# A change to a kernel

A Trainium2 kernel in raw Bass. Each change is traced through the code before it is run; then its result is given, and at the end why.

## The inputs

From the reference program:

~~~python
D_MODEL = 1024
BATCH = 1
SEQ = 512
DEPTH = 1
N_HEADS_A = 8
HEAD_DIM_A = 64
ROT_DIM = HEAD_DIM_A // 4
ROPE_THETA = 500000.0
N_HEADS_IDX = 8
HEAD_DIM_IDX = 64
TOPK_MAX = 256
Q_BLOCK = 128
N_HEADS_R = 4
HEAD_DIM_RK = 128
HEAD_DIM_RV = 256
RET_CHUNK = 128
RET_THETA = 10000.0
D_FF = 2816
NORM_EPS = 1e-6
NEG = -1e30
SPLIT_SIZES = (
    N_HEADS_A * HEAD_DIM_A,
    N_HEADS_A * HEAD_DIM_A,
    N_HEADS_A * HEAD_DIM_A,
    N_HEADS_IDX * HEAD_DIM_IDX,
    HEAD_DIM_IDX,
    N_HEADS_IDX,
    N_HEADS_R * HEAD_DIM_RK,
    N_HEADS_R * HEAD_DIM_RK,
    N_HEADS_R * HEAD_DIM_RV,
    N_HEADS_R * HEAD_DIM_RV,
    D_MODEL,
    D_MODEL,
)
D_IN = sum(SPLIT_SIZES)
D_MIX = D_MODEL
NSA_HEADS = 8
NSA_KV_GROUPS = 2
NSA_HEAD_DIM = 64
NSA_HPG = NSA_HEADS // NSA_KV_GROUPS
CMP_BLOCK = 32
CMP_STRIDE = 16
CMP_HIDDEN = 256
SLC_BLOCK = 64
SLC_TOPK = 8
WINDOW = 512
FORCE_SCORE = 1e4
GLA_HEADS = 4
GLA_DK = 64
GLA_DV = 128
GLA_GATE_RANK = 16
GLA_TAU = 16.0
def setup_inputs(seed=0):
    out = dict(first_inputs(seed))
    for name, value in second_inputs(seed + 1).items():
        if name != "x":
            out[name + "_2"] = value
    return out
def setup_inputs(seed=0):
    import zlib
    import numpy as np
    out = dict(_drawn_inputs(seed))
    spreads = {}
    factors = {'b_ada': 4.107,
     'norm1_w': 7.286,
     'gn_w': 8.0,
     'norm2_w': 7.428,
     'nsa_q_norm_2': 8.0,
     'nsa_k_norm_2': 8.0,
     'cmp_pos_k_2': 8.0,
     'cmp_pos_v_2': 2.724,
     'gla_b_gate_2': 2.895,
     'conv_b_2': 4.06,
     'gla_out_norm_2': 2.957}
    for name, (base, spread) in spreads.items():
        noise = np.random.default_rng([zlib.crc32(name.encode()), seed]).standard_normal(out[name].shape)
        drawn = base * np.exp(spread * noise) if base else spread * noise
        out[name] = __import__('jax').numpy.asarray(drawn.astype(out[name].dtype))
    for name, factor in factors.items():
        out[name] = (out[name] * factor).astype(out[name].dtype)
    return out
~~~

## The kernel

This version passes the check below. Parts that the changes do not touch are left out, as marked.

~~~python
import numpy as np
import concourse.bass as bass
from concourse import mybir
from contextlib import ExitStack
S, D, P, T = 512, 1024, 128, 4
FF = 2816
NEG = -1e30
GONE = -3e38
def const_columns():
    f = np.float32
    p = np.arange(P)
    tri = np.where(p[None, :] <= p[:, None], 0.0, NEG)
# ... lines 13 to 16 left out
    kdec = np.exp(log_g[None, :] * (P - 1.0 - p[:, None]))
    same = (p[:, None] // 64) == (p[None, :] // 64)
    upto = (same & (p[:, None] <= p[None, :])).astype(f)
    after = (same & (p[:, None] > p[None, :])).astype(f)
# ... lines 21 to 51 left out
    def block(key, w, rows, cols, kt=2, first=0, among=None, start=0):
# ... lines 53 to 97 left out
    def mark(self, *events):
        self.n += 1
        for ev in events:
            assert self.known or ev not in self.at, ev
            assert not self.known or self.at[ev] == self.n, ev
            self.at[ev] = self.n
        return self.sem, 1
    def of(self, event):
        return self.sem, (self.at[event] if self.known else 1)
# ... lines 107 to 113 left out
    def wait_ge(self, sem, value):
        if value > self.seen.get(sem.name, 0):
            self.seen[sem.name] = value
            self.eng.wait_ge(sem, value)
# ... lines 118 to 123 left out
class Weave:
    def __init__(self, ticks, begin):
        self.ticks, self.begin, self.k, self.due, self.sides = ticks, begin, 0, [], []
    def steps(self, name):
        while self.k < len(self.ticks) and self.ticks[self.k][0] == name:
            self.begin(self.k)
            yield self.ticks[self.k][1]
            self.k += 1
            self.run(self.k)
            for entry in list(self.sides):
                if self.k % entry[1] == 0 and next(entry[0], "end") == "end":
                    self.sides.remove(entry)
# ... lines 136 to 139 left out
    def after(self, n, f):
        self.due.append((self.k + n, f))
    def beside(self, side, every=1):
        self.sides.append([side, every])
# ... lines 144 to 152 left out
def schedule(chunks):
    place = {(c[0], c[1]): i for i, c in enumerate(chunks)}
    ticks = []
    def tok(key, nj):
        ticks.extend((key, (j, t), place[key, j], t == T - 1) for j in range(nj) for t in range(T))
    def tile(name, keys, nj, lead=4):
        parts = [(n, j) for n in range(len(keys)) for j in range(nj)]
        order = [(t, p) for half in (parts[:2], parts[2:]) for t in (0, 1) for p in half] + [(2, p) for p in parts[:lead]]
        for i, p in enumerate(parts):
            order.append((3, p))
            order += [(2, q) for q in parts[lead + i:lead + i + 1]]
        ticks.extend((name, (t, n, j), place[keys[n], j], t == T - 1) for t, (n, j) in order)
    def up(prefix):
        ticks.extend((prefix, (0, a, c), place[f"{prefix}0", c], a > 0) for a in (0, 256) for c in range(4))
        ticks.extend((prefix, (j, 0, c), place[f"{prefix}{j}", c], True) for j in range(1, 11) for c in range(4))
    def down(key):
        ticks.extend((key, (None, k), place[key, k], True) for k in range(16))
        ticks.extend((key, (t, k), place[key, k], t == T - 1) for t in range(T) for k in range(16, 22))
    for k in range(8):
# ... lines 172 to 178 stand in the diff
    for key in "ga1 gb0".split():
        tok(key, 4)
# ... lines 181 to 184 left out
    for key in ("rp1", "wo0", "wo1"):
# ... lines 186 to 202 left out
    avail, at, slot, before = [(v, None) for v in range(NH)], NP, {}, {}
# ... lines 204 to 240 left out
def program(nc, x_in, cst_in, prm_in, bc_in, brow_in, wst, out):
    f32, f32r = mybir.dt.float32, mybir.dt.float32r
    ALU, ACT, AX = mybir.AluOpType, mybir.ActivationFunctionType, mybir.AxisListType
    MUL, ADD, SUB, MAX, MIN = ALU.mult, ALU.add, ALU.subtract, ALU.max, ALU.min
# ... lines 245 to 247 left out
    place, ticks, hi_at, done_at, load_at, slot, before = schedule(chunks)
# ... lines 249 to 252 left out
    with ctx:
# ... lines 254 to 266 left out
        BC = sb("BC", [P, D])
        G = sb("G", [P, D])
# ... lines 269 to 272 left out
        ST = sb("ST", [P, 640])
# ... lines 274 to 276 left out
        XF = X[:, :, :].rearrange("p t d -> p (t d)")
        AFF = AF[:, :, :].rearrange("p a s -> p (a s)")
        ACCF = ACC[:, :, :].rearrange("p t d -> p (t d)")
        bank = [ctx.enter_context(nc.psum_tensor(f"bank{i}", [P, 512], f32)) for i in range(8)]
        dense, small = Count(sem("s_dense")), Count(sem("s_small"))
# ... lines 282 to 288 left out
        s_cst, s_cst2, s_prm, s_bc, s_out = (sem(n) for n in ("s_cst", "s_cst2", "s_prm", "s_bc", "s_out"))
# ... lines 290 to 292 left out
        def C(name, a=0, n=None):
            o, w = CO[name]
            return CST[:, o + a:o + (w if n is None else a + n)]
# ... lines 296 to 300 left out
        def tok(t):
            return slice(t * P, (t + 1) * P)
# ... lines 303 to 330 left out
        iqT = XF[:, 0:2048].rearrange("p (j s) -> p j s", j=4)
        ikT = XF[:, 2048:2560]
        MASK = {1: XF[:, 3456:3712], 2: XF[:, 3072:3456], 3: XF[:, 2560:3072]}
        TM = [A(11264 + 512 * i, 512) for i in range(4)]
        IK = [A(13312 + 128 * i, 128) for i in range(4)]
        IW = ST[:, 24:56].rearrange("p (t h) -> p t h", t=4)
        RL = [G[:, 512 * i:512 * i + 512] for i in range(2)]
        qrT = A(0, 2048).rearrange("p (h s) -> p h s", h=4)
        krT = A(2048, 2048).rearrange("p (h s) -> p h s", h=4)
        krd = A(4096, 2048).rearrange("p (t c) -> p t c", t=4)
        Y = A(6144, 4096).rearrange("p (t c) -> p t c", t=4)
        RS = A(10240, 1024).rearrange("p (h e) -> p h e", h=4)
        TA, TX = [A(11264 + 512 * i, 512) for i in range(3)], A(12800, 512)
        qaT = AF[:, 0:4, :]
        kaT = XF[:, 0:2048].rearrange("p (j s) -> p j s", j=4)
# ... lines 346 to 352 stand in the diff
        TG = [A(512 * i, 512) for i in range(4)]
        sga = A(0, 4096).rearrange("p (t c) -> p t c", t=4)
# ... lines 355 to 396 left out
        KEYS = {"kw": (AFF[:, 0:512], AFF[:, 512:1024], AFF[:, 1024:2048], kwT, W("gk", 128, 64)),
# ... lines 398 to 407 left out
        def tensor_program(e, on):
# ... lines 409 to 422 left out
            def turn(b, srcs, ready, event):
                on.wait_ge(*ready)
                claim(b)
                for j, s in enumerate(srcs):
                    x = tr(bank[b][:, j * P:(j + 1) * P], s)
                x.then_inc(*small.mark(event))
            def H(k, t):
# ... lines 430 to 432 left out
            def tokens(name, nk, n, lhs, ready, freed, each=lambda t: None):
                per = chunks[place[name, 0]][4]
                for j, t in w.steps(name):
                    i = place[name, j]
                    h, l = split_weights(i)
                    on.wait_ge(*w_lo.of(i))
                    if j == 0:
                        on.wait_ge(*ready(t))
                        claim(t)
                    for q in range(per):
                        k = per * j + q
                        x = mm3(bank[t][:, 0:n], lhs(k, t), (h[:, q, :], l[:, q, :]), k == 0, k == nk - 1)
                    events = [(name, t)] * (k == nk - 1) + [("used", i)] * (t == T - 1)
                    if events:
                        x.then_inc(*dense.mark(*events))
                    if k == nk - 1:
                        free[t] = freed(t)
                        each(t)
            def by_tile(name, keys, nk, lhs, ready, freed, each=lambda t: None, nb=4):
                for t, n, j in w.steps(name):
                    i, b = place[keys[n], j], (t * len(keys) + n) % nb
                    h, l = split_weights(i)
                    on.wait_ge(*w_lo.of(i))
                    if j == 0:
                        on.wait_ge(*ready(t))
                        claim(b)
                    for q in range(2):
                        k = 2 * j + q
                        x = mm3(bank[b][:, :], lhs(k, t), (h[:, q, :], l[:, q, :]), k == 0, k == nk - 1)
                    events = [(name, t, n)] * (k == nk - 1) + [("used", i)] * (t == T - 1)
                    if events:
                        x.then_inc(*dense.mark(*events))
                    if k == nk - 1:
                        free[b] = freed(t, n)
                        if n == len(keys) - 1:
                            each(t)
# ... lines 469 to 483 left out
            def norm_turn(tag, t):
                xn, _ = norm_rows(tag, t)
                on.wait_ge(*dve.of((tag, "rows", t)))
                for n, b in enumerate(norm_banks(tag, t)):
# ... lines 488 to 490 left out
                    x.then_inc(*small.mark((tag, "turned", t, n)))
# ... lines 492 to 509 left out
            def turn_heads(name, t, b, src, ready, n=4):
                turn(b, [src[:, tok(j)] for j in range(n)], ready, ("turn", name, t))
                free[b] = act.of((name, "T", t))
            for k, t in w.steps("iq"):
                i = place["iq", k // 2] if t < T else place["ik", 0]
# ... lines 515 to 519 left out
                if t < T:
                    x = mm3(bank[t][:, :], H(k, t), (h[:, k % 2, :], l[:, k % 2, :]), k == 0, k == 7)
                    events = [("iq", t)] * (k == 7) + [("used", i)] * (t == T - 1 and k % 2 == 1)
                    if events:
# ... lines 524 to 530 stand in the diff
                        x.then_inc(*dense.mark(("ik",), ("used", i)))
                        free[T] = act.of(("ik",))
                    if k + 2 < 8:
                        modulation(k + 2)
            def turn_ik():
                on.wait_ge(*act.of(("ik",)))
                claim(6)
                for t in range(T):
# ... lines 539 to 550 stand in the diff
                for i in (1, 2, 3):
# ... lines 552 to 558 stand in the diff
                            r = slice(64 * j, 64 * j + 64)
                            x = mm(bank[4 + j][:, 0:n], iqT[r, hp, tok(i)], ikT[r, 0:n], True, True)
                            x.then_inc(*small.mark(("index", i, 2 * hp + j)))
# ... lines 562 to 575 stand in the diff
            def retention():
                for t in range(T):
                    for hp in (0, 1):
                        hs, p = (2 * hp, 2 * hp + 1), 2 * t + hp
                        on.wait_ge(*act.of(("kr", "T", t)))
                        on.wait_ge(*act.of(("qr", "T", t)))
                        claim(4)
                        for i, h in enumerate(hs):
                            x = mm(bank[4][:, tok(i)], krT[:, h, tok(t)], qrT[:, h, tok(t)], True, True)
                        x.then_inc(*small.mark(("inner", t, hp)))
                        free[4] = dve.of(("inner", t, hp))
                        yield
                        yield
                        on.wait_ge(*dve.of(("inner", t, hp)))
                        on.wait_ge(*act.of((f"vr{hp}", t)))
                        if t:
                            on.wait_ge(*dve.of(("qd", t, hp)))
                            on.wait_ge(*dve.of(("state", t - 1, hs[1])))
                        claim(7)
                        for i, h in enumerate(hs):
                            o = bank[7][:, 256 * i:256 * i + 256]
                            x = mm(o, INR[p % 2][:, tok(i)], Y[:, t, 256 * h:256 * h + 256], True, t == 0)
                            if t:
                                x = mm(o, QD[p % 2][:, tok(i)], RS[:, h, :], False, True)
# ... lines 600 to 606 stand in the diff
                            x.then_inc(*small.mark(("update", t, hp)))
                            free[5] = dve.of(("state", t, hs[1]))
                        yield
                        yield
                        if hp:
# ... lines 612 to 619 stand in the diff
                n = len(a.units)
                def turn_part(u, j):
                    i, p = a.units[u][0], 2 * u + j
                    b, src = a.tbanks[p % len(a.tbanks)], a.scr[p % len(a.scr)]
                    turn(b, [src[:, tok(kb)] for kb in range(i + 1)], dve.of((a.tag, "scaled", p)), (a.tag, "turned", p))
# ... lines 625 to 749 left out
            def turn_full(t, i):
                src = T0[t]
# ... lines 752 to 759 left out
            def turn_gl():
# ... lines 761 to 764 left out
                x.then_inc(*small.mark(("gl", "turn")))
# ... lines 766 to 771 left out
            def compressed():
# ... lines 773 to 817 left out
                on.wait_ge(*dve.of(("ck", "two")))
# ... lines 819 to 845 left out
            def decays():
# ... lines 847 to 857 left out
                for t in range(T):
# ... lines 859 to 861 left out
                    on.wait_ge(s_cst2, 16)
                    claim(4)
                    mm(bank[4][:, 0:256], C("upto"), l, True, True).then_inc(*small.mark(("upto", t)))
                    free[4] = act.of(("e2", t))
                    claim(5)
                    mm(bank[5][:, 0:256], C("after"), l, True, True).then_inc(*small.mark(("after", t)))
# ... lines 868 to 962 left out
        def scalar_program(e, on):
# ... lines 964 to 973 left out
            def norm_root(tag, t, *ready):
# ... lines 975 to 977 left out
                if prev >= 0:
                    on.wait_ge(*small.of((tag, "turned", prev, 1)))
                ss = ST[:, 16 + t:17 + t]
                e.activation(xn, X[:, t, :], ACT.Square, scale=1.0 / 32, accum_out=ss).then_inc(*act.mark((tag, "mean", t)))
            def norm_gain(tag, t, used=None):
                full, prev = norm_full(tag, t)
                gain, shift = GAIN[tag]
                on.wait_ge(*small.of((tag, "turned", t, 0)))
# ... lines 986 to 998 left out
            def heads_out(name, t, b, dst):
                on.wait_ge(*small.of(("turn", name, t)))
                n = dst.shape[1]
                e.activation(dst[:, :, tok(t)], bank[b][:, 0:n * P].rearrange("p (j q) -> p j q", j=n), ACT.Copy).then_inc(*act.mark((name, "T", t)))
# ... lines 1003 to 1005 left out
            def rows_out(t):
                on.wait_ge(*small.of(("n1", "turned", t, 0)))
                e.activation(AF[:, 0:4, tok(t)], bank[norm_banks("n1", t)[0]][:, :].rearrange("p (j q) -> p j q", j=4), ACT.Copy).then_inc(
                    *act.mark(("n1", "gained", t)))
            def features(k):
# ... lines 1011 to 1016 left out
                e.activation(FUL[k % 2], AF[:, k, :], ACT.Identity, scale=gain, bias=shift).then_inc(*act.mark())
                e.activation(Hh[:, k, :], AF[:, k, :], ACT.Identity, scale=gain, bias=shift).then_inc(*act.mark(("n1", "high", k)))
# ... lines 1019 to 1023 left out
            split_high(place["ik", 0])
            split_high(place["iq", 0])
            features(0)
            for k, t in w.steps("iq"):
                if t == 1 and k < 7:
                    features(k + 1)
# ... lines 1030 to 1036 stand in the diff
            on.wait_ge(s_prm, 32)
            def ik_rows():
                on.wait_ge(*small.of(("ikrows",)))
                for t in range(T):
                    e.activation(IK[t][:, 0:72], bank[6][:, 72 * t:72 * t + 72], ACT.Copy).then_inc(*act.mark(("ikrows", t)))
            w.after(1, ik_rows)
            def index():
                for _ in range(12):
                    yield
                for i in (1, 2, 3):
                    n = (i + 1) * P
                    for h in range(8):
                        m = 8 * (i - 1) + h
                        on.wait_ge(*small.of(("index", i, h)))
                        if m >= 2:
# ... lines 1052 to 1075 stand in the diff
                        w.finish()
                    on.wait_ge(*dense.of(("va", t)))
                    on.wait_ge(*small.of(("update", 2, 1)))
                    e.activation(va[:, t, :], bank[t][:, :], ACT.Copy).then_inc(*act.mark(("va", t)))
            w.settle()
            def attention(a, extra=None):
                n = len(a.units)
                def exps(u):
                    i = a.units[u][0]
                    for p in (2 * u, 2 * u + 1):
                        sc, q = a.scr[p % len(a.scr)][:, 0:(i + 1) * P], p % 8
                        on.wait_ge(*dve.of((a.tag, "max", p)))
                        e.activation(sc, sc, ACT.Exp, scale=-1.0, bias=LEAST[:, q:q + 1], accum_out=SUMS[:, q:q + 1]).then_inc(*act.mark((a.tag, "exp", p)))
                def turn_part(u, j):
                    p, m = 2 * u + j, (a.units[u][0] + 1) * P
                    on.wait_ge(*small.of((a.tag, "turned", p)))
# ... lines 1092 to 1109 left out
            for n in (0, 1):
                for t, _, j in w.steps(f"gr{n}"):
                    if j == 3:
# ... lines 1113 to 1115 left out
                        e.activation(TG[t], bank[t % 2][:, :], ACT.Tanh, scale=0.5).then_inc(*act.mark(("tanh", n, t)))
# ... lines 1117 to 1125 left out
            for key, n, dst in (("ga1", 1, sga), ("gb0", 0, sgb)):
                for j, t in w.steps(key):
                    if j == 3:
                        on.wait_ge(*dense.of((key, t)))
                        e.activation(dst[:, t, 512 * n:512 * n + 512], bank[t][:, :], ACT.Sigmoid).then_inc(*act.mark((key, t)))
            def pair_high(name, t, n, b, k0, used):
                on.wait_ge(*small.of((name, "turn", t, n)))
# ... lines 1133 to 1197 left out
            def after_dn(t):
                def root():
# ... lines 1200 to 1203 left out
                    e.activation(xn, X[:, t, :], ACT.Square, scale=1.0 / 32, accum_out=ss).then_inc(*act.mark(("last", "mean", t)))
# ... lines 1205 to 1208 left out
            def keys_square(name, e_key):
# ... lines 1210 to 1212 left out
                e.activation(sq, kb, ACT.Square, scale=0.125).then_inc(*act.mark((name, "square")))
                def out_(u):
                    on.wait_ge(*small.of((name, "turn", u)))
# ... lines 1216 to 1233 left out
            def compressed():
# ... lines 1235 to 1244 left out
                for i in range(T):
                    on.wait_ge(*dve.of(("cmax", i)))
                    e.activation(PC[i % 2], PC[i % 2], ACT.Exp, scale=0.125).then_inc(*act.mark(("cexp", i)))
# ... lines 1248 to 1265 left out
            def decays():
# ... lines 1267 to 1275 left out
                on.wait_ge(*small.of(("full", "turn", T - 1, 1)))
                on.wait_ge(*small.of(("comp", 3)))
                for t in range(T):
                    yield
                    on.wait_ge(*small.of(("half", t)))
                    e.activation(dec[:, :, 2 * t:2 * t + 2], bank[5][:, 256:260].rearrange("p (j c) -> p j c", j=2), ACT.Exp, scale=1.0 / 16).then_inc(*act.mark(("dec", t)))
                    e.activation(E1[:, t, :], bank[4][:, 0:256], ACT.Exp, scale=1.0 / 16).then_inc(*act.mark())
                    e.activation(E2[:, t, :], bank[4][:, 0:256], ACT.Exp, scale=-1.0 / 16).then_inc(*act.mark(("e2", t)))
                    e.activation(kd[:, t, :], bank[5][:, 0:256], ACT.Exp, scale=1.0 / 16).then_inc(*act.mark(("kd", t)))
            w.beside(decays())
            for t, _, j in w.steps("2nq"):
                if j == 3:
                    on.wait_ge(*dense.of(("2nq", t, 0)))
                    on.wait_ge(*small.of(("gl", "turn")))
                    e.activation(TN[t], bank[t % 2][:, :], ACT.Copy).then_inc(*act.mark(("2nq", t)))
                    on.wait_ge(*act.now())
                    e.activation(SQ[t], TN[t], ACT.Square, scale=0.125).then_inc(*act.mark(("nq", "square", t)))
# ... lines 1293 to 1308 left out
            def linear():
# ... lines 1310 to 1313 left out
                for t in range(T):
# ... lines 1315 to 1323 left out
                    for par in (0, 1):
                        e.activation(t4[:, :, par, :], bank[(7, 5)[par]][:, 0:256].rearrange("p (j v) -> p j v", j=2), ACT.Square, scale=P ** -0.5).then_inc(*act.mark(("lsq", t, par)))
# ... lines 1326 to 1350 left out
            for j, a, c in w.steps("2up"):
# ... lines 1352 to 1355 left out
                if c == 3 and (j or a):
                    cw = W("cw").rearrange("p (w c) -> p w c", w=3)
                    for m in (0, 1):
                        for half in (0, 1):
# ... lines 1360 to 1364 left out
                            e.activation(CV[y], bank[m + 2 * half][:, :], ACT.Identity, scale=cw[:, 2, ch:ch + 1], bias=W("cb", ch, 1)).then_inc(*act.mark(("2up", "tap", ch)))
# ... lines 1366 to 1370 left out
        def vector_program(e, on):
            def consume(i):
                key, k, n = chunks[i][0], chunks[i][1], width(i)
                if key.startswith("ada"):
# ... lines 1375 to 1378 left out
                    e.scalar_tensor_tensor(out=acc, in0=raw[:, i % NR, 0:n], scalar=SC[:, k:k + 1], in1=acc, op0=MUL, op1=ADD).then_inc(*dve.mark(("sum", i)))
                    return
                on.wait_ge(*w_hi.of(i))
                e.tensor_tensor(LO[slot[i]][:, 0:n], raw[:, i % NR, 0:n], HI[slot[i]][:, 0:n].bitcast(f32), SUB).then_inc(*w_lo.mark(i))
# ... lines 1383 to 1389 left out
            def tt(o, a, b, op, *events):
                return e.tensor_tensor(o, a, b, op).then_inc(*dve.mark(*events))
            def ts(o, a, s1, s2, op0, op1, *events):
                x = e.tensor_scalar(o, a, s1, None, op0) if s2 is None else e.tensor_scalar(o, a, s1, s2, op0, op1)
                return x.then_inc(*dve.mark(*events))
            def stt(o, a, s, b, op0, op1, *events):
                return e.scalar_tensor_tensor(out=o, in0=a, scalar=s, in1=b, op0=op0, op1=op1).then_inc(*dve.mark(*events))
            def fold(o, a, op, *events):
                return e.tensor_reduce(o, a, axis=AX.X, op=op).then_inc(*dve.mark(*events))
            def copy(o, a, *events):
                return e.tensor_copy(o, a).then_inc(*dve.mark(*events))
            def recip(o, a, *events):
                return e.reciprocal(o, a).then_inc(*dve.mark(*events))
            def own():
                on.wait_ge(*dve.now())
# ... lines 1405 to 1409 left out
            def norm_gain(tag, t):
                full, prev = norm_full(tag, t)
                gain, shift = GAIN[tag]
                dst = full[:, 512:1024].rearrange("p (j q) -> p j q", j=4)
                on.wait_ge(*small.of((tag, "turned", t, 1)))
# ... lines 1415 to 1444 left out
            def rows_out(t):
                on.wait_ge(*small.of(("n1", "turned", t, 1)))
# ... lines 1447 to 1476 left out
            def rope(buf, heads, c, s, *events):
                p = buf.shape[0]
                tmp = RT[rt[0] % 2]
# ... lines 1480 to 1482 left out
                on.wait_ge(s_cst2, 16)
# ... lines 1484 to 1490 left out
            for k, t in w.steps("iq"):
# ... lines 1492 to 1498 left out
                if k == 7 and t < T:
                    on.wait_ge(*act.of(("iq", t)))
                    rope(TM[t].rearrange("p (h d) -> p h d", h=8), 8, *CA(t), ("iq", "roped", t))
            on.wait_ge(s_prm, 32)
            def ik_rows(t):
                on.wait_ge(*act.of(("ikrows", t)))
                ts(IW[:, t, :], IK[t][:, 64:72], 8 ** -0.5, None, MUL, None)
# ... lines 1506 to 1517 stand in the diff
                for i in (1, 2, 3):
                    n, acc = (i + 1) * P, MASK[i]
                    for h in range(8):
# ... lines 1521 to 1523 left out
                        if h == 0:
                            ts(acc, RL[m % 2][:, 0:n], wt, None, MUL, None, ("score", m))
                        else:
# ... lines 1527 to 1538 stand in the diff
                        m8 = (ST[:, 8:16], ST[:, 56:64])[r % 2]
                        own()
                        e.max(m8, acc).then_inc(*dve.mark())
# ... lines 1542 to 1555 stand in the diff
                tt(r2[:, :, 0:64], v[:, :, 64:128], C("sr", P * t, 64).unsqueeze(1).broadcast_to([P, 4, 64]), MUL)
# ... lines 1557 to 1572 stand in the diff
            w.settle()
            def retention():
                on.wait_ge(s_bc, 16)
                for t in range(T):
                    for hp in (0, 1):
                        hs, p, pc = (2 * hp, 2 * hp + 1), 2 * t + hp, slice(256 * hp, 256 * hp + 256)
                        on.wait_ge(*small.of(("inner", t, hp)))
                        if p >= 2:
                            on.wait_ge(*small.of(("ret", t - 1, hp)))
                        if t:
                            tt(QD[p % 2].rearrange("p (h s) -> p h s", h=2), qrT[:, 2 * hp:2 * hp + 2, tok(t)],
                               C("qdec")[:, pc].rearrange("p (h s) -> p h s", h=2), MUL, ("qd", t, hp))
                        tt(INR[p % 2], bank[4][:, 0:256], C("dmask")[:, pc], MUL, ("inner", t, hp))
                        yield
                        yield
                        on.wait_ge(*small.of(("ret", t, hp)))
                        if t < 3:
                            on.wait_ge(*small.of(("update", t, hp)))
                            for i, h in enumerate(hs):
                                u = bank[5][:, 256 * i:256 * i + 256]
                                if t == 0:
                                    copy(RS[:, h, :], u, ("state", t, h))
# ... lines 1595 to 1617 stand in the diff
            for j, t in w.steps("va"):
                if (j, t) == (3, 0):
                    w.finish()
            w.settle()
            def attention(a, mask, mready, coef, cready, extra=None):
                n = len(a.units)
                def scores(u):
                    i = a.units[u][0]
                    m = (i + 1) * P
                    for j in (0, 1):
# ... lines 1628 to 1630 left out
                        if p >= len(a.scr):
                            on.wait_ge(*small.of((a.tag, "turned", p - len(a.scr))))
# ... lines 1633 to 1635 left out
                def scale(u):
# ... lines 1637 to 1647 left out
                for u in range(n + 3):
# ... lines 1649 to 1652 left out
                    if u >= 3:
                        i, hp, br = a.units[u - 3]
                        if hp == 3 and br == a.last:
# ... lines 1656 to 1658 left out
                            tt(Al[:, :, tok(i)], bank[7][:, :].rearrange("p (j q) -> p j q", j=4), Ah[:, :, tok(i)].bitcast(f32), SUB, (a.tag, "out", i))
                    yield
            w.beside(attention(att1, lambda i: MASK[i] if i else C("cm", 384, 128), lambda i: dve.of(("mask", i)) if i else (s_cst2, 16), None, None), 2)
            def gate_y(n, t):
                y = Y[:, t, 512 * n:512 * n + 512]
                own()
                stt(y, TG[t], 1.0, y, ADD, MUL, (f"y{n}", t))
            for n in (0, 1):
                for t, _, j in w.steps(f"gr{n}"):
# ... lines 1668 to 1673 stand in the diff
            for t, _, j in w.steps("ga0"):
                if (t, j) == (0, 3):
# ... lines 1676 to 1679 left out
            def pair_low(name, t, n, b, k0):
                ho = Hh[:, k0:k0 + 4, tok(t)]
                on.wait_ge(*act.of((name, "high", t, n)))
                tt(Hl[:, k0:k0 + 4, tok(t)], bank[b][:, :].rearrange("p (j q) -> p j q", j=4), ho.bitcast(f32), SUB, (name, "low", t, n))
# ... lines 1684 to 1779 left out
            def keys(name):
                kb, sq, dup, dst, gain = KEYS[name]
# ... lines 1782 to 1786 left out
                def scale():
# ... lines 1788 to 1792 left out
                    tmp = RT[rt[0] % 2]
# ... lines 1794 to 1809 left out
            def take_gl():
                on.wait_ge(*small.of(("gl", "turn")))
                copy(glT[0:16, :], bank[6][0:16, :], ("gl",))
            def full(t, i):
                n = "kv"[i]
                on.wait_ge(*small.of(("full", "turn", t, i)))
                src = bank[4 + i][:, 0:256].rearrange("p (g a l c) -> p l g a c", g=2, l=8, c=2)
# ... lines 1817 to 1832 left out
            def take_gl():
                on.wait_ge(*small.of(("gl", "turn")))
                copy(glT[0:16, :], bank[6][0:16, :], ("gl",))
            pct, state = set(), set()
            def compressed():
# ... lines 1838 to 1850 left out
                src, ss = bank[4][0:64, 0:64].rearrange("p (g d) -> p g d", g=1), ST[0:64, 60:61]
# ... lines 1852 to 1926 left out
            for t, _, j in w.steps("2nq"):
                if j == 3:
# ... lines 1929 to 1932 left out
                    def scale(t=t, t3=t3, ss=ss):
# ... lines 1934 to 1959 left out
            def linear():
# ... lines 1961 to 1964 left out
                for t in range(T):
# ... lines 1966 to 1972 left out
                    for c in (0, 1):
# ... lines 1974 to 1982 left out
                        for j in range(2):
                            src = bank[4 + c][:, tok(j)]
# ... lines 1985 to 1989 left out
                    on.wait_ge(*small.of(("turn", "kt", T - 1)))
# ... lines 1991 to 2059 left out
        def pool_program(e, on):
            def root(ss, ready, event):
                on.wait_ge(*ready)
                e.tensor_scalar(ss, ss, 1e-6, None, ADD).then_inc(*pool.mark())
                on.wait_ge(*pool.now())
                e.tensor_tensor(ss, ss, C("mh")[0:ss.shape[0], 0:ss.shape[1]], ALU.pow).then_inc(*pool.mark(event))
            for t in range(T):
                root(ST[:, 16 + t:17 + t], act.of(("n1", "mean", t)), ("n1", "root", t))
# ... lines 2068 to 2078 stand in the diff
                root(ST[:, 20 + t:21 + t], act.of(("last", "mean", t)), ("last", "root", t))
                root(ST[:, 16 + t:17 + t], act.of(("n3", "mean", t)), ("n3", "root", t))
# ... lines 2081 to 2090 left out
        def sync_program(e, on):
# ... lines 2092 to 2133 left out
            e.dma_start(CST[:, early:NCST], cst_in[:, early:NCST]).then_inc(s_cst2, 16)
            e.dma_start(BC[:, :], bc_in[0]).then_inc(s_bc, 16)
            for name in dict.fromkeys(tk[0] for tk in ticks):
                for what in w.steps(name):
                    if name == "ga0" and what == (0, 0, 3):
                        on.wait_ge(*small.of(("a1", "value", len(att1.units) - 1)))
                        e.dma_start(BC[:, :], bc_in[1]).then_inc(s_bc, 16)
# ... lines 2141 to 2151 left out
                    if (name, what) == ("2kw", (3, 2)):
                        on.wait_ge(*small.of(("ks", "turn", 1)))
# ... lines 2154 to 2206 left out
    for _, _, w, k, kt, cr in weight_plan():
# ... lines 2208 to 2227 left out
~~~

## The check

Each version is built for the chip and then run in the instruction-level simulator with its race detector on. The run must end, and the outputs must be finite and agree with the reference within bounds. A version can fail by a data race, a semaphore race, a deadlock, NaN or inf, wrong values, a read of memory that it has not written, or a refusal by the build. The simulator fills memory that was never written with NaN and refuses most reads of bytes that still belong to an earlier tile. The race detector takes semaphore waits and drains, with what follows from them, as order. Queue order serves between TensorE's matmuls and transposes, except in the row-tile case below; on another engine it does not order a compute instruction's write after an earlier compute instruction's read, whatever the distance. It also counts as data races, when nothing orders them, two engines on one PSUM bank and 32-partition quadrant, reads included; two matmuls from different row tiles of one tiling mode into one bank and quadrant; and two Pool instructions in which different Q7 cores both read or both write the same 16 partitions, the cores being counted from each operand's start partition. A wait on an engine's compute instruction covers its earlier compute instructions. Most reads of SBUF or PSUM bytes last written under another tensor's name are refused, padding included.

## Change 1, to the kernel above

~~~diff
--- before.py
+++ after.py
@@ -172,7 +172,10 @@
         ticks.extend(("iq", (k, t), place["iq", k // 2], t == T - 1 and k % 2 == 1) for t in range(T))
         ticks.append(("iq", (k, T), place["ik", 0] if k == 7 else place["iq", k // 2], k == 7))
     for key in "qr kr vr0 vr1 qa ka va".split():
-        tok(key, 4)
+        if key[0] == "v":
+            tok(key, 4)
+        else:
+            tile(key, [key], 4, 2)
     tile("gr0", ["gr0"], 4, 2)
     tile("gr1", ["gr1"], 4, 2)
     tile("ga0", ["ga0"], 4, 2)
@@ -346,7 +349,6 @@
         va = A(4096, 2048).rearrange("p (t c) -> p t c", t=4)
         INR = [A(13312 + 256 * i, 256) for i in range(2)]
         QD = [G[:, 256 * i:256 * i + 256] for i in range(2)]
-        NRM = [G[:, 512 + 256 * i:768 + 256 * i] for i in range(2)]
         STAT = ST[:, 576:640]
         RT = [ST[:, 64 + 256 * i:64 + 256 * i + 256] for i in range(2)]
         LEAST, SUMS = ST[:, 592:600], ST[:, 600:608]
@@ -524,7 +526,7 @@
                         x.then_inc(*dense.mark(*events))
                     if k == 7:
                         free[t] = act.of(("iq", t))
-                        w.after(9 + t, lambda t=t: turn_heads("iq", t, 6 + t % 2, TM[t], dve.of(("iq", "roped", t))))
+                        w.after(4 + t, lambda t=t: turn_heads("iq", t, 6 + t % 2, TM[t], dve.of(("iq", "roped", t))))
                 else:
                     x = mm3(bank[T][0:72, :], (h[:, k, :], l[:, k, :]), (Hh[:, k, :], Hl[:, k, :]), k == 0, k == 7)
                     if k == 7:
@@ -539,12 +541,11 @@
                     x = tr(bank[6][:, 72 * t:72 * t + 72], G[0:72, tok(t)])
                 x.then_inc(*small.mark(("ikrows",)))
                 free[6] = act.of(("ikrows", T - 1))
-            def turn_ik2(t):
-                turn(7, [IK[t]], dve.of(("ik", "two", t)), ("turn", "ik", t))
-                free[7] = dve.of(("ik", "T", t))
+            def turn_ik2():
+                turn(7, IK, dve.of(("ik", "two", T - 1)), ("turn", "ik"))
+                free[7] = dve.of(("ik", "T"))
             w.after(1, turn_ik)
-            for t in range(T):
-                w.after(7, lambda t=t: turn_ik2(t))
+            w.after(7, turn_ik2)
             def index():
                 for _ in range(12):
                     yield
@@ -552,7 +553,7 @@
                     n = (i + 1) * P
                     for hp in range(4):
                         on.wait_ge(*act.of(("iq", "T", i)))
-                        on.wait_ge(*dve.of(("ik", "T", T - 1)))
+                        on.wait_ge(*dve.of(("ik", "T")))
                         claim(4)
                         claim(5)
                         for j in (0, 1):
@@ -562,14 +563,16 @@
                             free[4 + j] = act.of(("relu", i, 2 * hp + j))
                         yield
                         yield
+                        if i > 1:
+                            yield
             w.beside(index())
             def turned(name, delay, src, roped):
                 def each(t):
-                    w.after(delay + t, lambda: turn_heads(name, t, 6 + t % 2 if name in ("qr", "kr") else 6, src(t), dve.of((name, roped, t))))
+                    w.after(delay, lambda: turn_heads(name, t, 6 + t % 2 if name in ("qr", "kr") else 6, src(t), dve.of((name, roped, t))))
                 return each
             H1 = lambda t: dve.of(("n1", "low", 7))
-            tokens("qr", 8, 512, H, H1, lambda t: dve.of(("qr", "read", t)), turned("qr", 3, lambda t: TA[t % 3], "roped"))
-            tokens("kr", 8, 512, H, H1, lambda t: dve.of(("kr", "read", t)), turned("kr", 3, lambda t: TA[(4 + t) % 3], "roped"))
+            by_tile("qr", ["qr"], 8, H, H1, lambda t, n: dve.of(("qr", "read", t)), turned("qr", 6, lambda t: TA[t % 3], "roped"))
+            by_tile("kr", ["kr"], 8, H, H1, lambda t, n: dve.of(("kr", "read", t)), turned("kr", 6, lambda t: TA[(4 + t) % 3], "roped"))
             for key in ("vr0", "vr1"):
                 tokens(key, 8, 512, H, H1, lambda t, key=key: act.of((key, t)))
             w.settle()
@@ -600,7 +603,7 @@
                         x.then_inc(*small.mark(("ret", t, hp)))
                         free[7] = dve.of(("normed", t, hp))
                         if t < 3:
-                            on.wait_ge(*dve.of(("krd", t)))
+                            on.wait_ge(*act.of(("krd", t)))
                             claim(5)
                             for i, h in enumerate(hs):
                                 x = mm(bank[5][:, 256 * i:256 * i + 256], krd[:, t, tok(h)], Y[:, t, 256 * h:256 * h + 256], True, True)
@@ -612,8 +615,8 @@
                             yield
                             yield
             w.beside(retention())
-            tokens("qa", 8, 512, H, H1, lambda t: act.of(("qa", t)), turned("qa", 4, lambda t: TM[t], "roped"))
-            tokens("ka", 8, 512, H, H1, lambda t: act.of(("ka", t)), turned("ka", 4, lambda t: TM[t], "roped"))
+            by_tile("qa", ["qa"], 8, H, H1, lambda t, n: act.of(("qa", t)), turned("qa", 5, lambda t: TM[t], "roped"))
+            by_tile("ka", ["ka"], 8, H, H1, lambda t, n: act.of(("ka", t)), turned("ka", 5, lambda t: TM[t], "roped"))
             tokens("va", 8, 512, H, H1, lambda t: act.of(("va", t)), lambda t: w.finish() if t == 0 else None)
             w.settle()
             def attention(a, query, key, value, ready, vready, extra=None):
@@ -1030,7 +1033,7 @@
                 if k == 7 and t < T:
                     on.wait_ge(*dense.of(("iq", t)))
                     e.activation(TM[t], bank[t][:, :], ACT.Copy).then_inc(*act.mark(("iq", t)))
-                    w.after(9 + t, lambda t=t: heads_out("iq", t, 6 + t % 2, iqT))
+                    w.after(4 + t, lambda t=t: heads_out("iq", t, 6 + t % 2, iqT))
                 if (k, t) == (7, T):
                     on.wait_ge(*dense.of(("ik",)))
                     e.activation(G[0:72, 0:512], bank[T][0:72, :], ACT.Copy).then_inc(*act.mark(("ik",)))
@@ -1052,24 +1055,55 @@
                             on.wait_ge(*dve.of(("score", m - 2)))
                         e.activation(RL[m % 2][:, 0:n], bank[4 + h % 2][:, 0:n], ACT.Relu, scale=0.125).then_inc(*act.mark(("relu", i, h)))
                         yield
+                        if i > 1 and h % 2:
+                            yield
             w.beside(index())
-            for name, dst in (("qr", qrT), ("kr", krT)):
-                for j, t in w.steps(name):
-                    if j == 3:
-                        w.after(3 + t, lambda name=name, t=t, dst=dst: heads_out(name, t, 6 + t % 2, dst))
+            for t, _, j in w.steps("qr"):
+                if j == 3:
+                    w.after(6, lambda t=t: heads_out("qr", t, 6 + t % 2, qrT))
+            def decayed_keys(t):
+                tmp = TA[(4 + t) % 3]
+                on.wait_ge(*dve.of(("kr", "roped", t)))
+                on.wait_ge(s_cst2, 16)
+                for h in range(4):
+                    x = e.activation(krd[:, t, tok(h)], tmp[:, tok(h)], ACT.Identity, scale=C("kdec", h, 1))
+                x.then_inc(*act.mark(("krd", t)))
+            for t, _, j in w.steps("kr"):
+                if j == 3:
+                    if t < 3:
+                        w.after(6, lambda t=t: decayed_keys(t))
+                    w.after(6, lambda t=t: heads_out("kr", t, 6 + t % 2, krT))
             for n in (0, 1):
                 for j, t in w.steps(f"vr{n}"):
                     if j == 3:
                         on.wait_ge(*dense.of((f"vr{n}", t)))
                         e.activation(Y[:, t, 512 * n:512 * n + 512], bank[t][:, :], ACT.Copy).then_inc(*act.mark((f"vr{n}", t)))
             w.settle()
+            def retention():
+                for t in range(T):
+                    for hp in (0, 1):
+                        yield
+                        yield
+                        yield
+                        on.wait_ge(*dve.of(("normed", t, hp)))
+                        on.wait_ge(*pool.of(("dev", t, hp)))
+                        q = 20 + 2 * ((2 * t + hp) % 2)
+                        for i in (0, 1):
+                            y = Y[:, t, 512 * hp + 256 * i:512 * hp + 256 * i + 256]
+                            x = e.activation(y, y, ACT.Identity, scale=STAT[:, q + i:q + i + 1])
+                        x.then_inc(*act.mark(("yr", hp, t)))
+                        yield
+                        if hp:
+                            yield
+                            yield
+            w.beside(retention())
             for name, dst in (("qa", qaT), ("ka", kaT)):
-                for j, t in w.steps(name):
+                for t, _, j in w.steps(name):
                     if j == 3:
-                        on.wait_ge(*dense.of((name, t)))
-                        on.wait_ge(*(dve.of(("krd", T - 1)) if name == "qa" else small.of(("turn", "qa", t))))
+                        on.wait_ge(*dense.of((name, t, 0)))
+                        on.wait_ge(*small.of(("turn", "kr", T - 1) if name == "qa" else ("turn", "qa", t)))
                         e.activation(TM[t], bank[t][:, :], ACT.Copy).then_inc(*act.mark((name, t)))
-                        w.after(4 + t, lambda name=name, t=t, dst=dst: heads_out(name, t, 6, dst))
+                        w.after(5, lambda name=name, t=t, dst=dst: heads_out(name, t, 6, dst))
             for j, t in w.steps("va"):
                 if j == 3:
                     if t == 0:
@@ -1506,12 +1540,11 @@
                 rope(IK[t][:, 0:64].rearrange("p (h d) -> p h d", h=1), 1, *CA(t), ("ik", "roped", t))
                 own()
                 copy(IK[t][:, 64:128], IK[t][:, 0:64], ("ik", "two", t))
-            def ik_out(t):
-                on.wait_ge(*small.of(("turn", "ik", t)))
-                copy(ikT[:, tok(t)].unsqueeze(1), bank[7][:, 0:P].rearrange("p (j q) -> p j q", j=1), ("ik", "T", t))
+            def ik_out():
+                on.wait_ge(*small.of(("turn", "ik")))
+                copy(ikT, bank[7][:, :], ("ik", "T"))
             w.after(1, lambda: [ik_rows(t) for t in range(T)])
-            for t in range(T):
-                w.after(7, lambda t=t: ik_out(t))
+            w.after(7, ik_out)
             def index():
                 for _ in range(12):
                     yield
@@ -1527,12 +1560,14 @@
                             own()
                             stt(acc, RL[m % 2][:, 0:n], wt, acc, MUL, ADD, ("score", m))
                         yield
+                        if i > 1 and h % 2:
+                            yield
                     own()
                     tt(acc[:, i * P:n], acc[:, i * P:n], C("cm", 384, 128), ADD, ("scored", i))
                     scored.add(i)
             def choose():
                 for i in (1, 2, 3):
-                    while i not in scored:
+                    while i not in scored or ticks[w.k - 1][0] in ("qr", "kr"):
                         yield
                     acc = MASK[i]
                     for r in range(16):
@@ -1542,14 +1577,16 @@
                         own()
                         e.match_replace(out=acc, in_to_replace=m8, in_values=acc, imm_value=GONE).then_inc(*dve.mark())
                         yield
+                        if not ticks[w.k - 1][0].startswith("vr") or i > 1 and r % 2:
+                            yield
                     own()
                     ts(acc, acc, -2e38, NEG, ALU.is_gt, MUL, ("mask", i))
             scored = set()
             w.beside(index())
-            w.beside(choose(), 2)
+            w.beside(choose())
             def rope_full(name, t, tmp, prev):
                 v, r2 = bank[t][:, :].rearrange("p (h d) -> p h d", h=4), TX.rearrange("p (h d) -> p h d", h=4)
-                on.wait_ge(*dense.of((name, t)))
+                on.wait_ge(*dense.of((name, t, 0)))
                 on.wait_ge(*prev)
                 own()
                 tt(tmp.rearrange("p (h d) -> p h d", h=4), v, C("cr", P * t, P).unsqueeze(1).broadcast_to([P, 4, P]), MUL)
@@ -1557,16 +1594,14 @@
                 tt(r2[:, :, 64:128], v[:, :, 0:64], C("sr", P * t + 64, 64).unsqueeze(1).broadcast_to([P, 4, 64]), MUL, (name, "read", t))
                 own()
                 tt(tmp, tmp, TX, ADD, (name, "roped", t))
-            for j, t in w.steps("qr"):
+            for t, _, j in w.steps("qr"):
                 if j == 3:
                     rope_full("qr", t, TA[t % 3], small.of(("turn", "iq", T - 1)) if t < 3 else small.of(("turn", "qr", t - 3)))
-            for j, t in w.steps("kr"):
+            for t, _, j in w.steps("kr"):
                 if j == 3:
-                    tmp = TA[(4 + t) % 3]
-                    rope_full("kr", t, tmp, small.of(("turn", "qr", t + 1) if t < 3 else ("turn", "kr", 0)))
-                    own()
-                    tt(krd[:, t, :].rearrange("p (h d) -> p h d", h=4), tmp.rearrange("p (h d) -> p h d", h=4),
-                       C("kdec").unsqueeze(2).broadcast_to([P, 4, P]), MUL, ("krd", t))
+                    if t == 3:
+                        on.wait_ge(*act.of(("krd", 0)))
+                    rope_full("kr", t, TA[(4 + t) % 3], small.of(("turn", "qr", t + 1) if t < 3 else ("turn", "kr", 0)))
             for key in ("vr0", "vr1"):
                 for _ in w.steps(key):
                     pass
@@ -1595,23 +1630,25 @@
                                 else:
                                     cd = float(np.exp(np.float64(128.0) * np.log(1.0 - 2.0 ** (-5.0 - h))))
                                     stt(RS[:, h, :], RS[:, h, :], cd, u, MUL, ADD, ("state", t, h))
-                        for i in (0, 1):
+                        if p >= 2:
+                            on.wait_ge(*pool.of(("dev", t - 1, hp)))
+                        s = 12 + 4 * (p % 2)
+                        for i, h in enumerate(hs):
                             e.bn_stats(STAT[:, 6 * i:6 * i + 6], bank[7][:, 256 * i:256 * i + 256]).then_inc(*dve.mark())
                             own()
-                            e.bn_aggr(STAT[:, 12 + 2 * i:14 + 2 * i], STAT[:, 6 * i:6 * i + 6]).then_inc(*dve.mark(*[("stats", t, hp)] * i))
-                        yield
-                        on.wait_ge(*pool.of(("dev", t, hp)))
+                            e.bn_aggr(STAT[:, s + 2 * i:s + 2 * i + 2], STAT[:, 6 * i:6 * i + 6]).then_inc(*dve.mark(*[("stats", t, hp)] * i))
+                        own()
                         for i, h in enumerate(hs):
-                            ts(NRM[i], bank[7][:, 256 * i:256 * i + 256], STAT[:, 12 + 2 * i:13 + 2 * i], STAT[:, 18 + i:19 + i], SUB, MUL, *[("normed", t, hp)] * i)
-                            own()
-                            tt(Y[:, t, 256 * h:256 * h + 256], NRM[i], BC[:, 256 * h:256 * h + 256], MUL, *[("yr", hp, t)] * i)
+                            stt(Y[:, t, 256 * h:256 * h + 256], bank[7][:, 256 * i:256 * i + 256], STAT[:, s + 2 * i:s + 2 * i + 1], BC[:, 256 * h:256 * h + 256],
+                                SUB, MUL, *[("normed", t, hp)] * i)
+                        yield
                         yield
                         if hp:
                             yield
                             yield
             w.beside(retention())
             for name in ("qa", "ka"):
-                for j, t in w.steps(name):
+                for t, _, j in w.steps(name):
                     if j == 3:
                         on.wait_ge(*act.of((name, t)))
                         rope(TM[t].rearrange("p (h d) -> p h d", h=8), 8, *CA(t), (name, "roped", t))
@@ -1668,6 +1705,7 @@
                     if j == 3:
                         y = Y[:, t, 512 * n:512 * n + 512]
                         on.wait_ge(*act.of(("tanh", n, t)))
+                        on.wait_ge(*act.of(("yr", n, t)))
                         stt(y, bank[t % 2][:, :], 0.5, y, MUL, MUL, (f"gr{n}", t))
                         w.after(3 + t, lambda n=n, t=t: gate_y(n, t))
             w.settle()
@@ -2068,11 +2106,12 @@
             for t in range(T):
                 for hp in (0, 1):
                     on.wait_ge(*dve.of(("stats", t, hp)))
-                    if (t, hp) != (0, 0):
-                        on.wait_ge(*dve.of(("normed", t - (not hp), not hp)))
-                    e.tensor_scalar(STAT[:, 18:20], STAT[:, 12:16].rearrange("p (h c) -> p h c", c=2)[:, :, 1], 1e-6, None, ADD).then_inc(*pool.mark())
+                    if t:
+                        on.wait_ge(*act.of(("yr", hp, t - 1)))
+                    s, q = 12 + 4 * hp, 20 + 2 * hp
+                    e.tensor_scalar(STAT[:, q:q + 2], STAT[:, s:s + 4].rearrange("p (h c) -> p h c", c=2)[:, :, 1], 1e-6, None, ADD).then_inc(*pool.mark())
                     on.wait_ge(*pool.now())
-                    e.tensor_tensor(STAT[:, 18:20], STAT[:, 18:20], C("mh", 0, 2), ALU.pow).then_inc(*pool.mark(("dev", t, hp)))
+                    e.tensor_tensor(STAT[:, q:q + 2], STAT[:, q:q + 2], C("mh", 0, 2), ALU.pow).then_inc(*pool.mark(("dev", t, hp)))
             for t in range(T):
                 root(ST[:, 16 + t:17 + t], act.of(("n2", "mean", t)), ("n2", "root", t))
             for t in range(T):
~~~

### Trace

1. Hunks in order.
- `schedule`: qr, kr, qa, ka move from `tok` to `tile(key, [key], 4, 2)`; payload becomes (t, 0, j).
- `NRM` (G 512:1024) goes.
- PE: iq turns at 4+t; one `turn_ik2` on bank 7; event ("ik","T"); extra yields in index; `by_tile` for qr, kr, qa, ka on banks 0-3; `krd` is awaited from ACT.
- ACT: `decayed_keys` writes `krd`; new `retention` scales Y; the qa wait changes.
- DVE: `ik_out` copies 512 columns; `choose` is repaced; `rope_full` waits on (name,t,0); the `krd` multiply goes; statistics are double-buffered; one `stt` replaces `ts`+`tt`; the gate waits on ("yr",n,t).
- Pool: STAT slots s=12+4hp, q=20+2hp, and a wait on ACT "yr".

2. Tick order. With four parts, `tile` gives (t,j): 00 01 10 11 02 03 12 13 20 21 30 22 31 23 32 33. The j=3 ticks have offsets 5, 7, 13, 15. Each (2,j) precedes (3,j), so ("used", i) at t=3 is the last use. iq fills 0-39, qr 40-55, kr 56-71, vr0 72-87, vr1 88-103, qa 104-119, ka 120-135, va 136-151. `by_tile` uses bank (t*1+0)%4 = t and marks (name,t,0); `rope_full` and the qa/ka copies wait on that name. Slot allocation in `schedule` is left out; gr0 already uses the same pattern.

3. iq and ik turns. iq t ends at tick 35+t, so its turn is due at 39, 41, 43, 45. `turn_ik` is at 41 and `turn_ik2` at 47. Bank 6 sees iq0, ikrows, iq2, then qr0 at 51, each after `claim(6)` on the bank's last reader. Bank 7 sees iq1, iq3, ik, then qr1 at 53, which claims `dve.of(("ik","T"))`. The wait on ("ik","two",3) covers all four IK rows. `ikT` is XF 2048:2560, 512 columns, so the copy matches `bank[7][:, :]`. The index reader waits on the new name.

4. TA reuse. Are qr and kr turned before overwrites? qr ropes at 45, 47, 53, 55 and is turned at 51, 53, 59, 61. kr ropes at 61, 63, 69, 71 into TA1, TA2, TA0, TA1. Their waits are turn qr 1 (53), 2 (59), 3 (61) and turn kr 0 (67), all issued earlier. TA1 at t=3 also has a new reader, krd 0 on ACT (67); `on.wait_ge(*act.of(("krd", 0)))` covers it.

5. `decayed_keys` runs at 67, 69, 75 for t<3; PE reads `krd` only for t<3. It waits on the rope and on `s_cst2`. Each of four `Identity` calls takes `C("kdec", h, 1)`, a [P,1] scale, legal on ScalarE. Only the fourth increments, and a wait on it covers the others.

6. Later ACT writes of the same bytes: qa's `Copy` writes TM[0], TM[1], TM[2], which are TA0-2, read by krd 2, 0 and 1 on ACT. Queue order does not settle a write after a read, and turn kr 3 does not reach krd 2. However qa's matmuls on bank t first claim `act.of(("vr1", t))`, which ACT issues after krd 2. The copy waits on `dense.of((name, t, 0))`, so the chain ACT krd, ACT vr1, PE, ACT qa holds. TM[3] is TX, used by DVE only; turn kr 3 waits on that rope, which follows every TX read.

7. Index and choose. PE, ACT and DVE all start at 53 and spend 8, 12, 12 steps on i=1, 2, 3, ending at 84. ACT's relu m waits on score m-2, two or three steps back; PE claims earlier relus. `choose` starts at 73 after kr; mask 1 lands about 89, mask 2 about 115, mask 3 about 147. `finish` comes at va's (3,0), tick 148. The loop on qr/kr names cannot spin in a drain after vr. The bodies of `settle` and `finish` are left out.

8. qa/ka turns. All use bank 6: 114, 116, 122, 124, then 130, 132, 138, 140, each claimed after the previous `heads_out`. ka copies at 125, 127, 133, 135 wait on qa turns at 114, 116, 122, 124. No cycle there.

9. Retention steps. PE, DVE and ACT each spend 4 steps for hp=0 and 6 for hp=1, starting at 105. For p=0: inner at 105, ret and statistics at 107, ACT scaling at 108. The last ACT scaling, p=7, is at 142, before 148. DVE's (1,0) waits on dev(0,0); Pool needs only stats(0,0). Pool's (1,0) waits on stats(1,0) and ACT yr(0,0). Every wait points back, so no deadlock.

10. STAT slots. Even p uses 12:16 and 20:22, odd p 16:20 and 22:24. `bn_aggr` at p overwrites bytes Pool read at p-2: `pool.of(("dev", t - 1, hp))` covers that, and DVE's own read is covered by the `own()` calls between. Pool rewriting q waits on `act.of(("yr", hp, t - 1))`, which waited on dev two units back, so Pool's own earlier access is ordered as well.

11. Arithmetic and Y. `stt` forms (u-mean)*BC from one PSUM tensor, one SBUF tensor and a pointer scalar; the Trainium skill's PSUM page allows at most one tensor input from PSUM and does not count pointer scalars. ACT then multiplies by the inverse deviation, so the product is unchanged. Y still holds v for ret and update: DVE waits on ret, and on update while t<3, before writing. ACT waits on "normed" and "dev". The gate waits on ("yr", n, t) with n matching hp.

12. STAT 16:24 is also `LEAST` (ST 592:600). DVE formerly waited on every dev; now, ahead of attention's maxima, it has no direct wait for dev(3,*) or for ACT's last reads of 20:24. Can attention's maxima overwrite them early? `attention` is left out in part, but exps wait on a "max" event and the maxima need PE scores. PE's first gr0 tick claims bank 0, `act.of(("va", 0))`, before the attention side first runs. ACT marks ("va",0) after `finish`, hence after yr(1,3), which waited on dev(3,1). So PE scores, and DVE's use of them, follow both readers.

13. G: with `NRM` gone, QD (0:512) overlays only RL, finished by 84. INR overlays IK, last read by PE at 47; DVE's wait on ("inner",0,0) covers that.

14. Weighing. No fault follows from the printed lines. The riskiest new accesses are ACT's late reads of STAT 20:24 under `LEAST`, closed by PE's claim on ("va",0), and qa's copies over TA, closed by the vr1 claims. What remains open is unseen code that may use an old event name or the old tick shape. The version is expected to pass.

Verdict before the run: it passes the check (chance of passing: 84 in 100).

### Result

The version passed the check. It also gave the right result on a Trainium2 chip.

## Why change 1 passed

A near version deadlocked:

~~~text
DeadlockException: Deadlock detected!
simulate(): machine quiescent with 47 timeline(s) still parked — deadlock:
  core 0 I-101: parked on SemWait { wait: SyncWait { sync_type: semaphore, id: 104, ant_name: Some("s_w_lo"), wait_mode: sem_ge_imm, wait_value: Some(10), wait_reg: None }, receive_overhead_ns: 0 }
  core 0 I-2691: parked on SemWait { wait: SyncWait { sync_type: semaphore, id: 105, ant_name: Some("s_dve"), wait_mode: sem_ge_imm, wait_value: Some(258), wait_reg: None }, receive_overhead_ns: 35 }
[cut]
~~~

From that version to this one (the hunks that bear on the fault; one other is left out):

~~~diff
--- before.py
+++ after.py
@@ -527,5 +527,5 @@
                     if k == 7:
                         free[t] = act.of(("iq", t))
-                        w.after(9 + t, lambda t=t: turn_heads("iq", t, 6 + t % 2, TM[t], dve.of(("iq", "roped", t))))
+                        w.after(4 + t, lambda t=t: turn_heads("iq", t, 6 + t % 2, TM[t], dve.of(("iq", "roped", t))))
                 else:
                     x = mm3(bank[T][0:72, :], (h[:, k, :], l[:, k, :]), (Hh[:, k, :], Hl[:, k, :]), k == 0, k == 7)
@@ -542,10 +542,9 @@
                 x.then_inc(*small.mark(("ikrows",)))
                 free[6] = act.of(("ikrows", T - 1))
-            def turn_ik2(t):
-                turn(7, [IK[t]], dve.of(("ik", "two", t)), ("turn", "ik", t))
-                free[7] = dve.of(("ik", "T", t))
+            def turn_ik2():
+                turn(7, IK, dve.of(("ik", "two", T - 1)), ("turn", "ik"))
+                free[7] = dve.of(("ik", "T"))
             w.after(1, turn_ik)
-            for t in range(T):
-                w.after(7, lambda t=t: turn_ik2(t))
+            w.after(7, turn_ik2)
             def index():
                 for _ in range(12):
@@ -1035,5 +1034,5 @@
                     on.wait_ge(*dense.of(("iq", t)))
                     e.activation(TM[t], bank[t][:, :], ACT.Copy).then_inc(*act.mark(("iq", t)))
-                    w.after(9 + t, lambda t=t: heads_out("iq", t, 6 + t % 2, iqT))
+                    w.after(4 + t, lambda t=t: heads_out("iq", t, 6 + t % 2, iqT))
                 if (k, t) == (7, T):
                     on.wait_ge(*dense.of(("ik",)))
@@ -1542,10 +1541,9 @@
                 own()
                 copy(IK[t][:, 64:128], IK[t][:, 0:64], ("ik", "two", t))
-            def ik_out(t):
-                on.wait_ge(*small.of(("turn", "ik", t)))
-                copy(ikT[:, tok(t)].unsqueeze(1), bank[7][:, 0:P].rearrange("p (j q) -> p j q", j=1), ("ik", "T", t))
+            def ik_out():
+                on.wait_ge(*small.of(("turn", "ik")))
+                copy(ikT, bank[7][:, :], ("ik", "T"))
             w.after(1, lambda: [ik_rows(t) for t in range(T)])
-            for t in range(T):
-                w.after(7, lambda t=t: ik_out(t))
+            w.after(7, ik_out)
             def index():
                 for _ in range(12):
~~~

The easiest place to break is DVE's first `rope_full` for qr. It waits on `small.of(("turn", "iq", T - 1))`. With `tile`, qr's (0, 0, 3) moves from tick 52 (40+12) to tick 45 (40+5). The line `w.after(4 + t, ...)` makes PE's iq turn 3 due at 38+7 = 45, so PE issues it after tick 44's body, with nothing queued ahead that needs DVE's qr rope.

The near version kept `w.after(9 + t, ...)`, due at 38+12 = 50. DVE parked at tick 45. Before 50, PE reaches the ik turns due at 47: turn 1 claims bank 7 through `free[7] = dve.of(("ik", "T", t))` for t = 0. That copy is `ik_out`, also due at 47, behind DVE's parked rope. PE waits on DVE and DVE on PE.

The message shows parked waits on `s_w_lo` and `s_dve`. It names no engine and is cut, so I-2691 is not matched to PE's claim; I-101 is likely something starved behind DVE. The old order was safe because 50 came before 52. The deciding rule is from the code: each engine's stream is in order, so a wait must not precede work its producer needs first. Whether the 4+t shift alone, without the merged ik turn, would suffice: not run.

The trace in hindsight. The forecast was right. One detail is false, without harm: step 13 says that QD overlays only `RL`, but ACT's ik copy `G[0:72, 0:512]`, which `turn_ik` reads at 41, uses the same bytes, well before any QD write. Steps 3 and 4 hold the deciding numbers, the iq turn 3 due at 45 and the qr rope at 45, but never join them: step 4 lists kr's waits and leaves out qr's wait on `("turn", "iq", T - 1)`. Step 9's "Every wait points back, so no deadlock" covers retention only, so the riskiest wait stayed unclosed. Steps 2, 7 and 12 rest partly on left-out bodies (slot allocation, `settle`, `finish`, attention). The pass settles for the simulator the open doubt of step 14 about unseen old event names and tick shapes; the chip run is a separate pass.

To carry over. When a change reorders the ticks of a kernel with hand-placed delays, recompute for every moved wait the tick of its producer, and check that the producing engine needs nothing before that tick that stands behind the wait on the waiting engine.
